# A change to a kernel

A Trainium2 kernel in raw Bass. Each change is traced through the code before it is run; then its result is given, and at the end why.

## The inputs

From the reference program:

~~~python
D_MODEL = 1024
BATCH = 1
SEQ = 256
DEPTH = 1
DEC_BATCH = 8
DEC_SEQ = 1
PAST_LEN = 2048
PAGE_SIZE = 128
D_MIX = D_MODEL
HEAD_DIM = 64
D_ATTN = D_MIX // 2
N_HEADS = D_ATTN // HEAD_DIM
N_KV = 2
Q_PER_KV = N_HEADS // N_KV
D_KV = N_KV * HEAD_DIM
WINDOW = 128
BLOCK = WINDOW
D_SSM = D_MIX - D_ATTN
SSM_H = 16
SSM_G = D_SSM // SSM_H
SSM_P = 64
D_IN = D_ATTN + 2 * D_KV + D_SSM
DT_MIN = 0.001
DT_MAX = 0.1
N_EXPERTS = 32
TOP_K = 4
D_FF = D_MODEL
SWIGLU_LIMIT = 7.0
SWIGLU_ALPHA = 1.702
PLE_DIM = 256
EPS = 1e-5
kernel_name = 'hymba_s5_swa_sink_moe_ple_step'
~~~

The reference program's inputs, by name, type and shape:

~~~text
x_prompt: float32 [1, 256, 1024]
x_sample: float32 [8, 1, 1024]
cache_k_win: float32 [1, 8, 128, 2, 64]
cache_v_win: float32 [1, 8, 128, 2, 64]
state_ssm_re: float32 [1, 8, 32, 64]
state_ssm_im: float32 [1, 8, 32, 64]
p_prompt: float32 [1, 1, 256, 256]
p_sample: float32 [1, 8, 1, 256]
norm_mix: float32 [1, 1024]
w_in: float32 [1, 1024, 1280]
sinks: float32 [1, 8]
ssm_lam_re: float32 [1, 32, 64]
ssm_lam_im: float32 [1, 32, 64]
ssm_log_step: float32 [1, 32]
ssm_b_re: float32 [1, 32, 64, 16]
ssm_b_im: float32 [1, 32, 64, 16]
ssm_c_re: float32 [1, 32, 16, 64]
ssm_c_im: float32 [1, 32, 16, 64]
ssm_d: float32 [1, 32, 16]
w_glu: float32 [1, 512, 512]
b_glu: float32 [1, 512]
norm_attn_out: float32 [1, 512]
norm_ssm_out: float32 [1, 512]
w_out: float32 [1, 1024, 1024]
norm_ffn: float32 [1, 1024]
w_router: float32 [1, 1024, 32]
b_router: float32 [1, 32]
w_up: float32 [1, 32, 1024, 2048]
b_up: float32 [1, 32, 2048]
w_down: float32 [1, 32, 1024, 1024]
b_down: float32 [1, 32, 1024]
norm_ple: float32 [1, 1024]
w_ple_gate: float32 [1, 1024, 1024]
w_ple_proj: float32 [1, 256, 1024]
norm_final: float32 [1024]
~~~

## The kernel

This version passes the check below. Parts that the changes do not touch are left out, as marked.

~~~python
from contextlib import ExitStack
import numpy as np
import concourse.bass as bass
from concourse import mybir
F32 = mybir.dt.float32
I32 = mybir.dt.int32
U32 = mybir.dt.uint32
ALU = mybir.AluOpType
ACT = mybir.ActivationFunctionType
AX = mybir.AxisListType
P = 128
D = 1024
SEQ, NB = 256, 8
T = SEQ + NB
KD = D // P
# ... lines 16 to 18 left out
G, H, S = 32, 16, 64
# ... lines 20 to 22 left out
ST = G // 2
NE, TOPK, FF = 32, 4, 1024
PLE = 256
# ... lines 26 to 32 stand in the diff
FAR = 1e30
K_ID, K_TRI, K_ONE = 0, P, 2 * P
K_DIST = 3 * P
K_SBIAS = K_DIST + 2 * P
K_PAR = K_SBIAS + WIN + 1
K_HALF = K_PAR + 2
# ... lines 39 to 49 stand in the diff
    k[:, K_ID:K_ID + P] = np.eye(P)
    k[:, K_TRI:K_TRI + P] = i[:, None] < i[None]
    k[:, K_ONE:K_ONE + P] = 1.0
    dist = i[:, None] + WIN - np.arange(2 * P)[None]
# ... lines 54 to 58 left out
    k[:, K_PAR + 1] = (i // H) % 2 == 1
    k[:64, K_HALF] = r % HEADS < HEADS // KV
    k[:64, K_HALF + 1] = r % HEADS >= HEADS // KV
# ... lines 62 to 67 stand in the diff
    with ctx:
        def sb(name, shape, dt=F32):
            return ctx.enter_context(nc.sbuf_tensor(name, shape, dt))
        def sem(name):
            return ctx.enter_context(nc.semaphore(name))
        ps = ctx.enter_context(nc.psum_tensor("ps", [P, 8, 512], F32))
# ... lines 74 to 87 left out
        w_pp = ring_up[:, 4].rearrange("p (k n) -> p k n", k=2)
        kst = sb("kst", [P, K_N])
        ident = kst[:, K_ID:K_ID + P]
        tri = kst[:, K_TRI:K_TRI + P]
        ones = kst[:, K_ONE:K_ONE + P]
        x_tok = sb("x_tok", [P, 3, D])
        n_tok = sb("n_tok", [P, 3, D])
        fa = sb("fa", [P, KD, T])
        fb = sb("fb", [P, KD, T])
        vecs = sb("vecs", [P, V_N])
# ... lines 98 to 109 stand in the diff
        def part(n):
            used[0] += n
            assert used[0] <= R_N, used[0]
            return region[:, used[0] - n:used[0]]
        proj = part(10 * T).rearrange("p (k t) -> p k t", k=10)
# ... lines 115 to 127 left out
        last = part(2 * ST).rearrange("p (r a) -> p r a", r=2)
# ... lines 129 to 152 left out
        s_ownT = sb("s_ownT", [NB, 64])
        top = sb("top", [P, 3, 48])
        top_i = sb("top_i", [P, 3, 8], U32)
        pick = sb("pick", [P, TOPK, NE])
# ... lines 157 to 179 stand in the diff
            return t.unsqueeze(2).to_broadcast([t.shape[0], t.shape[1], n])
        (ld_x, ld_win, ld_wglu, ld_wout, ld_vec, ld_par, ld_b, ld_c, ld_x0, ld_sink, ld_cache,
         ld_router, ld_bup, ld_gate_w, ld_p) = (sem(n) for n in (
            "ld_x", "ld_win", "ld_wglu", "ld_wout", "ld_vec", "ld_par", "ld_b", "ld_c", "ld_x0",
            "ld_sink", "ld_cache", "ld_router", "ld_bup", "ld_gate_w", "ld_p"))
# ... lines 185 to 210 stand in the diff
            for c in range(2):
                sp.dma_start(x_tok[:, c], x_p[c * P:(c + 1) * P, :]).then_inc(ld_x, 16)
            sp.dma_start(x_tok[0:NB, 2], x_s).then_inc(ld_x, 16)
            sp.dma_start(kst[:], A["shape_constants"]).then_inc(ld_x, 16)
            w = A["w_in"][0].rearrange("(k p) n -> p k n", p=P)
            for k in range(0, KD, 4):
                sp.dma_start(w_in[:, k:k + 4], w[:, k:k + 4]).then_inc(ld_win, 16)
            sp.dma_start(w_glu, A["w_glu"][0].rearrange("(k p) n -> p k n", p=P)).then_inc(ld_wglu, 16)
            sp.dma_start(w_out[:], A["w_out"][0].rearrange("(k p) n -> p k n", p=P)).then_inc(ld_wout, 16)
# ... lines 220 to 226 stand in the diff
            up_w = A["w_up"][0].rearrange("e (k p) n -> e k p n", p=P)
            dn_w = A["w_down"][0].rearrange("e (s k p) n -> e s p k n", p=P, k=2)
            def expert(e, t, first=False):
                for k in range(UP):
                    if first:
                        sp.wait_ge(*((Z["q_ps"], 6) if k < 5 else (Z["glu_ps"], KM) if k == 5 else (Z["s5_free"], 1)))
                    else:
                        sp.wait_ge(Z["up_free"], t * UP + (k + 1 - UP))
                    sp.dma_start(ring_up[:, k], up_w[bass.ds(e, 1), k].rearrange("e p n -> (e p) n")
                                 ).then_inc(up_in[k], 16)
                for s in range(DN):
                    if first:
                        sp.wait_ge(Z["mix_ps"], KD)
                    else:
# ... lines 241 to 260 stand in the diff
            sp.dma_start(O[1].rearrange("b l d -> (b l) d"), n_tok[0:NB, 2]).then_inc(Z["st_y"], 16)
            sp.wait_ge(Z["st_y"], 48)
            sp.wait_ge(Z["st_k"], 32 + 16 * 8)
        @block.gpsimd
        def _(pool):
            n = [0]
            def chain(ins):
                n[0] += 1
                ins.then_inc(pool_step, 1)
                pool.wait_ge(pool_step, n[0])
            tt = nc.gpsimd.tensor_tensor
            def cmul(out, a, b, s1, sh):
                chain(tt(s1, a[1], b[1], ALU.mult))
                chain(tt(out[0], a[0], b[0], ALU.mult))
                chain(tt(out[0], out[0], s1, ALU.subtract))
# ... lines 276 to 281 stand in the diff
                for par in range(2):
                    chain(nc.gpsimd.tensor_scalar(c_bd[:, r, :, par * S:par * S + S], c_raw[:, r],
                                                  kst[:, K_PAR + par:K_PAR + par + 1], sign, ALU.mult, ALU.mult))
            nc.gpsimd.nop().then_inc(Z["c_ready"], 1)
            pool.wait_ge(Z["par_sb"], 1)
# ... lines 287 to 290 left out
            for r, (f0, f1, op) in enumerate(((fr, fi, ALU.subtract), (fi, fr, ALU.add))):
# ... lines 292 to 294 left out
                for par in range(2):
                    rows_ = slice(par * S, par * S + S)
                    chain(tt(b_bd[rows_, r, :, par * H:par * H + H], t1[rows_], t2[rows_], op))
            nc.gpsimd.nop().then_inc(Z["b_ready"], 1)
# ... lines 299 to 336 left out
            nc.gpsimd.memset(b_up, 0.0).then_inc(Z["hot_rdy"], 1)
            def hot(e, t, first=False):
# ... lines 339 to 353 stand in the diff
            pe.wait_ge(ld_x, 64)
            pe.wait_ge(ld_vec, 16 * 7)
            tr(bank(7, V_N), rows[0:V_N, 0:P], ident[0:V_N, 0:V_N]).then_inc(Z["vec_ps"], 1)
# ... lines 357 to 377 left out
            pe.wait_ge(Z["c_ready"], 1)
# ... lines 379 to 383 left out
            pe.wait_ge(Z["par_sb"], 1)
# ... lines 385 to 387 left out
            pe.wait_ge(Z["b_ready"], 1)
# ... lines 389 to 396 left out
            def drive(i):
# ... lines 398 to 400 left out
                rows_ = slice(32 * j, 32 * j + 32)
# ... lines 402 to 561 left out
            for o in range(KD):
                b_ = (0, 1, 2, 3)[o % 4]
# ... lines 564 to 569 left out
                m.then_inc(Z["mix_ps"], 1)
# ... lines 571 to 580 left out
            for c, (t0, nt) in enumerate(CHUNKS):
                pe.wait_ge(Z["norm_scaled"], 3 + c + 1)
                for half in range(2):
                    b_ = (0, 1, 2, 3, 6, 7)[2 * c + half]
# ... lines 585 to 589 left out
            pe.wait_ge(ld_router, 64)
# ... lines 591 to 596 left out
            for c, (t0, nt) in enumerate(CHUNKS):
                for k in range(c):
                    mm(ps[:, 5, c * NE:(c + 1) * NE], ones, mask[:, k, :], start=(k == 0), stop=False)
                mm(ps[:, 5, c * NE:(c + 1) * NE], tri[0:nt, :], mask[0:nt, c, :], start=(c == 0), stop=True)
            for c, (t0, nt) in enumerate(CHUNKS):
                m = mm(ps[:, 5, 3 * NE:4 * NE], ones[0:nt, :], mask[0:nt, c, :], start=(c == 0), stop=(c == 2))
            m.then_inc(Z["cnt_ps"], 1)
# ... lines 604 to 664 stand in the diff
                        pe.wait_ge(dn_in[f // 2], 16 * t + 16)
                    for half in range(2):
                        m = mm(ps[64 * half:64 * half + 64, O_B, :], act_t[:, f % 4, 64 * (f // 4):64 * (f // 4) + 64],
# ... lines 668 to 684 stand in the diff
            m.then_inc(Z["pT_ps"], 1)
            pe.wait_ge(Z["pT_sb"], 1)
            for o in range(KD):
                b_ = 2 + o % 3
                if o >= 3:
                    pe.wait_ge(Z["pp_sb"], o - 2)
                for k in range(2):
                    m = mm(bank(b_, T), w_pp[:, k, o * P:(o + 1) * P], p_t[:, k, :], start=(k == 0), stop=(k == 1))
                m.then_inc(Z["pp_ps"], 1)
            for c, (t0, nt) in enumerate(CHUNKS):
                pe.wait_ge(Z["norm_scaled"], 6 + c + 1)
                for half in range(2):
                    b_ = (0, 1, 6, 7, 5, 2)[2 * c + half]
                    if b_ == 2:
                        pe.wait_ge(Z["pp_sb"], KD)
                    for k in range(4):
                        m = tr(ps[:, b_, k * nt:(k + 1) * nt],
                               n_tok[0:nt, c, (4 * half + k) * P:(4 * half + k + 1) * P], ident[0:nt, 0:nt])
                    m.then_inc(Z["norm_ps"], 1)
# ... lines 704 to 714 left out
            for o in range(KD):
                b_ = o % 4
# ... lines 717 to 725 left out
        def _(act):
            f = nc.scalar.activation
            n = [0]
            def chain(ins):
                n[0] += 1
                ins.then_inc(act_step, 1)
                act.wait_ge(act_step, n[0])
            r0 = 0
            for name, k in (("norm_mix", 8), ("norm_ffn", 8), ("norm_ple", 8), ("norm_attn_out", 4),
                            ("norm_ssm_out", 4)):
                act.dma_start(rows[r0:r0 + k, 0:P], A[name][0].rearrange("(k p) -> k p", p=P)).then_inc(ld_vec, 16)
                r0 += k
            act.dma_start(rows[r0:r0 + 4, 0:P], A["ssm_d"][0].rearrange("(k g) h -> k (g h)", k=4)).then_inc(ld_vec, 16)
            act.dma_start(rows[r0 + 4:r0 + 8, 0:P], A["b_glu"][0].rearrange("(k p) -> k p", p=P)).then_inc(ld_vec, 16)
# ... lines 740 to 744 left out
            for r, name in enumerate(("ssm_c_re", "ssm_c_im")):
                act.dma_start(c_raw[:, r], A[name][0].rearrange("(k g) h p -> (g h) k p", k=4)).then_inc(ld_c, 16)
            for r, name in enumerate(("ssm_b_re", "ssm_b_im")):
                act.dma_start(b_raw[:, r], A[name][0].rearrange("(k g) p h -> (g p) k h", g=2)).then_inc(ld_b, 16)
            for r, name in enumerate(("state_ssm_re", "state_ssm_im")):
                act.dma_start(rows[:, (10 + r) * P:(11 + r) * P],
                              A[name][0].rearrange("b (k g) p -> (b k) (g p)", g=2)).then_inc(ld_x0, 16)
            act.dma_start(sink_b, A["sinks"][0].partition_broadcast(P)).then_inc(ld_sink, 16)
            for b_ in range(NB):
                act.dma_start(sink_s[HEADS * b_:HEADS * (b_ + 1), :], A["sinks"][0].unsqueeze(1)).then_inc(ld_sink, 16)
# ... lines 755 to 857 left out
            f(y_t, proj[:, 6:10], ACT.Gelu_apprx_tanh).then_inc(Z["gelu"], 1)
            for c in range(KM):
                act.wait_ge(Z["glu_ps"], c + 1)
                if c >= 2:
                    act.wait_ge(Z["ssm_y"], c - 1)
                f(kc_t.rearrange("p b n -> p (b n)")[:, (c % 2) * T:(c % 2 + 1) * T], bank(c, T), ACT.Sigmoid,
                  bias=vecs[:, V_GLU + c:V_GLU + c + 1]).then_inc(Z["glu_sig"], 1)
# ... lines 865 to 868 left out
            for c in range(KM):
# ... lines 870 to 872 left out
                f(sq[:, c % 2], fb[:, 4 + c, :], ACT.Square).then_inc(Z["ssm_sq"], 1)
            act.wait_ge(Z["ssm_ssq"], KM)
            act.wait_ge(Z["ssm_root"], 1)
            f(sq[:, 1], sq[:, 0], ACT.Sqrt).then_inc(Z["ssm_root"], 1)
            for r in range(2):
                act.dma_start(O[8 + r][0].rearrange("b (k g) p -> (b k) (g p)", g=2), x0_t[:, r]).then_inc(Z["st_k"], 16)
                act.dma_start(O[4 + r][0, 0].rearrange("(k g) p -> k (g p)", g=2), mini[0:ST, r * P:(r + 1) * P]
                              ).then_inc(Z["st_k"], 16)
            for o in range(KD):
                act.wait_ge(Z["mix_ps"], o + 1)
                f(fa[:, o, :], bank(o % 4, T), ACT.Copy).then_inc(Z["mix_sb"], 1)
            for c, (t0, nt) in enumerate(CHUNKS):
                act.wait_ge(Z["back_add"], 4 + c)
                f(n_tok[0:nt, c], x_tok[0:nt, c], ACT.Square, accum_out=stat[0:nt, c, 0:1]).then_inc(Z["norm_ssq"], 1)
            act.wait_ge(Z["norm_ssq"], 12)
            for c, (t0, nt) in enumerate(CHUNKS):
                f(stat[0:nt, c, 1:2], stat[0:nt, c, 0:1], ACT.Sqrt).then_inc(Z["norm_root"], 1)
            act.wait_ge(Z["topv"], 1)
            for c, (t0, nt) in enumerate(CHUNKS):
# ... lines 892 to 917 stand in the diff
                if c == 0:
                    act.wait_ge(Z["all_added"], 1)
                f(n_tok[0:nt, c], x_tok[0:nt, c], ACT.Square, accum_out=stat[0:nt, c, 0:1]).then_inc(Z["norm_ssq"], 1)
            act.wait_ge(Z["norm_ssq"], 18)
            for c, (t0, nt) in enumerate(CHUNKS):
                f(stat[0:nt, c, 1:2], stat[0:nt, c, 0:1], ACT.Sqrt).then_inc(Z["norm_root"], 1)
            for o in range(KD):
                act.wait_ge(Z["pp_ps"], o + 1)
                f(fa[:, o, :], bank(2 + o % 3, T), ACT.Copy).then_inc(Z["pp_sb"], 1)
            for o in range(KD):
                act.wait_ge(Z["gz_ps"], o + 1)
                if o >= 2:
                    act.wait_ge(Z["gz_mul"], o - 1)
                f(sg_t[:, o % 2], bank(o % 4, T), ACT.Sigmoid).then_inc(Z["gz_sig"], 1)
            for c, (t0, nt) in enumerate(CHUNKS):
                act.wait_ge(Z["back_add"], 6 + 4 + c)
                f(n_tok[0:nt, c], x_tok[0:nt, c], ACT.Square, accum_out=stat[0:nt, c, 0:1]).then_inc(Z["norm_ssq"], 1)
            act.wait_ge(Z["norm_ssq"], 24)
            for c, (t0, nt) in enumerate(CHUNKS):
                f(stat[0:nt, c, 1:2], stat[0:nt, c, 0:1], ACT.Sqrt).then_inc(Z["norm_root"], 1)
            act.wait_ge(Z["st_k"], 32 + 16 * 8)
        @block.vector
        def _(dve):
            V = nc.vector
            n = [0]
            def chain(ins):
                n[0] += 1
                ins.then_inc(dve_step, 1)
                dve.wait_ge(dve_step, n[0])
# ... lines 947 to 1134 left out
            V.engine_nop().then_inc(Z["state_s"], 1)
# ... lines 1136 to 1139 left out
            V.engine_nop().then_inc(Z["ypre"], 1)
            dve.wait_ge(Z["last_in"], ST)
            V.engine_nop().then_inc(Z["s5_free"], 1)
# ... lines 1143 to 1148 left out
            V.tensor_scalar(sq[:, 0], bank(6, T), 1.0 / D_SSM, EPS, ALU.mult, ALU.add).then_inc(Z["ssm_root"], 1)
# ... lines 1150 to 1155 left out
            for half in range(2):
                for c, (t0, nt) in enumerate(CHUNKS):
                    n_ += 1
                    dve.wait_ge(Z["back_ps"], n_)
                    xh = x_tok[0:nt, c, 512 * half:512 * half + 512]
                    V.tensor_tensor(xh, xh, ps[0:nt, 4 + (n_ - 1) % 2, :], ALU.add).then_inc(Z["back_add"], 1)
            norm_rows(1)
            for c, (t0, nt) in enumerate(CHUNKS):
                for half in range(2):
                    dve.wait_ge(Z["norm_ps"], 6 + 2 * c + half + 1)
                    b_ = (0, 1, 2, 3, 6, 7)[2 * c + half]
                    V.tensor_tensor(fb[:, 4 * half:4 * half + 4, t0:t0 + nt],
                                    ps[:, b_, 0:4 * nt].rearrange("p (k n) -> p k n", k=4),
                                    col(vecs[:, V_FFN + 4 * half:V_FFN + 4 * half + 4], nt), ALU.mult
                                    ).then_inc(Z["norm_sb"], 1)
# ... lines 1171 to 1177 stand in the diff
            for c, (t0, nt) in enumerate(CHUNKS):
                r = slice(0, nt)
                chain(V.tensor_tensor(logits[r, c], ps[r, 4, c * NE:(c + 1) * NE], router_b[r], ALU.add))
# ... lines 1181 to 1184 left out
            V.engine_nop().then_inc(Z["topv"], 1)
            for c, (t0, nt) in enumerate(CHUNKS):
                r = slice(0, nt)
                iota = kst[r, K_IOTA:K_IOTA + NE].unsqueeze(1).to_broadcast([nt, TOPK, NE])
# ... lines 1189 to 1194 left out
                chain(V.tensor_reduce(gate[r, c, 0:NE], pick[r].rearrange("p k e -> p e k"), AX.X, ALU.add))
            V.engine_nop().then_inc(Z["mask_sb"], 1)
            dve.wait_ge(Z["cnt_ps"], 1)
# ... lines 1198 to 1234 stand in the diff
                dve.wait_ge(dve_loop, 2 * t + 1)
                dve.wait_ge(Z["g_rdy"], t + 1)
                V.scalar_tensor_tensor(u_lim, u_lim, 1.0, g_lim, ALU.add, ALU.mult).then_inc(dve_loop, 1)
# ... lines 1238 to 1259 stand in the diff
                    dve.wait_ge(Z["norm_ps"], 12 + 2 * c + half + 1)
                    b_ = (0, 1, 6, 7, 5, 2)[2 * c + half]
                    V.tensor_tensor(fb[:, 4 * half:4 * half + 4, t0:t0 + nt],
                                    ps[:, b_, 0:4 * nt].rearrange("p (k n) -> p k n", k=4),
                                    col(vecs[:, V_PLE + 4 * half:V_PLE + 4 * half + 4], nt), ALU.mult
                                    ).then_inc(Z["norm_sb"], 1)
            def residual(half):
                for c, (t0, nt) in enumerate(CHUNKS):
                    n_ = 3 * half + c
                    dve.wait_ge(Z["back_ps"], 6 + n_ + 1)
                    xh = x_tok[0:nt, c, 512 * half:512 * half + 512]
                    V.tensor_tensor(xh, xh, ps[0:nt, 4 + n_ % 2, :], ALU.add).then_inc(Z["back_add"], 1)
            dve.wait_ge(Z["pp_sb"], KD)
            for o in range(KD):
                dve.wait_ge(Z["gz_sig"], o + 1)
                V.tensor_tensor(fa[:, o, :], fa[:, o, :], sg_t[:, o % 2], ALU.mult).then_inc(Z["gz_mul"], 1)
# ... lines 1276 to 1279 left out
            dve.wait_ge(ld_router, 64)
            for c, (t0, nt) in enumerate(CHUNKS):
                V.scalar_tensor_tensor(n_tok[0:nt, c], x_tok[0:nt, c], stat[0:nt, c, 2:3], final_g[0:nt, :], ALU.mult,
                                       ALU.mult).then_inc(Z["f_out"], 1)
# ... lines 1284 to 1304 left out
~~~

## The check

Each version is built for the chip and then run in the instruction-level simulator with its race detector on. The run must end, and the outputs must be finite and agree with the reference within bounds. A version can fail by a data race, a semaphore race, a deadlock, NaN or inf, wrong values, a read of memory that it has not written, or a refusal by the build. The simulator fills memory that was never written with NaN and refuses most reads of bytes that still belong to an earlier tile. The race detector takes semaphore waits and drains, with what follows from them, as order. Queue order serves between TensorE's matmuls and transposes, except in the row-tile case below; on another engine it does not order a compute instruction's write after an earlier compute instruction's read, whatever the distance. It also counts as data races, when nothing orders them, two engines on one PSUM bank and 32-partition quadrant, reads included; two matmuls from different row tiles of one tiling mode into one bank and quadrant; and two Pool instructions in which different Q7 cores both read or both write the same 16 partitions, the cores being counted from each operand's start partition. A wait on an engine's compute instruction covers its earlier compute instructions. Most reads of SBUF or PSUM bytes last written under another tensor's name are refused, padding included.

## Change 1, to the kernel above

~~~diff
--- before.py
+++ after.py
@@ -26,7 +26,8 @@
 EPS = 1e-5
 LIMIT, ALPHA = 7.0, 1.702
 C = 64
-ROUNDS = -(-T // C)
+PAIRS = NE // 2
+VISITS = T * TOPK // (C + 1)
 CHUNKS = [(0, P), (P, P), (SEQ, NB)]
 SLOPES = [2.0 ** (-8.0 * (h + 1.0) / HEADS) for h in range(HEADS)]
 SCALE = HD ** -0.5
@@ -39,11 +40,12 @@
 K_SAME = K_HALF + 2
 K_OWN = K_SAME + 64
 K_IOTA = K_OWN + NB
-K_N = K_IOTA + C
+K_NTH = K_IOTA + C
+K_OF = K_NTH + NE
+K_N = K_OF + 4
 V_MIX, V_FFN, V_PLE, V_OUT, V_D, V_GLU, V_N = 0, 8, 16, 24, 32, 36, 40
 AT_QKV, AT_KVTOK, AT_B0, AT_B0V, AT_B1, AT_B1V, AT_S, AT_SV = 1, 3, 4, 5, 7, 8, 10, 12
 UP, DN = 8, 4
-DVE_LOOP = 6
 def shape_constants():
     k = np.zeros((P, K_N), np.float32)
     i = np.arange(P)
@@ -62,6 +64,9 @@
     k[:64, K_SAME:K_SAME + 64] = r[:, None] // HEADS == r[None] // HEADS
     k[:64, K_OWN:K_OWN + NB] = r[:, None] // HEADS == np.arange(NB)[None]
     k[:, K_IOTA:K_IOTA + C] = np.arange(C)[None]
+    k[:, K_NTH:K_NTH + NE] = i[:, None] % NE == np.arange(NE)[None]
+    k[:, K_OF] = C * (i // NE + 1)
+    k[:, K_OF + 1] = i % NE
     return k
 def hybrid_layer(nc, A, O):
     ctx = ExitStack()
@@ -98,12 +103,17 @@
         final_g = sb("final_g", [P, D])
         router = sb("router", [P, KD, NE])
         router_b = sb("router_b", [P, NE])
-        b_down = sb("b_down", [NE, D])
+        b_down = sb("b_down", [P, D])
         stat = sb("stat", [P, 3, 4])
         rank = sb("rank", [P, 3, NE + 1])
         gate = sb("gate", [P, 3, NE + 1])
-        n_max = sb("n_max", [P, 1])
-        n_int = sb("n_int", [1, 1], I32)
+        vis = sb("vis", [P, NE + 8 + 3 * VISITS])
+        v_cnt, v_flag, v_pos = vis[:, 0:NE], vis[:, NE:NE + 1], vis[:, NE + 1:NE + 2]
+        v_hot = vis[:, NE + 4:NE + 4 + VISITS]
+        v_first = vis[:, NE + 4 + VISITS:NE + 4 + 2 * VISITS]
+        v_from = vis[:, NE + 4 + 2 * VISITS:NE + 4 + 3 * VISITS]
+        v_rank = vis[:, NE + 4 + 3 * VISITS:NE + 4 + 3 * VISITS + 3]
+        vis_int = sb("vis_int", [1, VISITS + 1], I32)
         R_N = 12100
         region = sb("region", [P, R_N])
         used = [0]
@@ -157,23 +167,23 @@
         used[0] = 0
         b_up = part(2 * FF)
         one_hot = part(C)
-        sel = part(3 * C).rearrange("p (c s) -> p c s", c=3)
+        sel = part(3 * 2 * C).rearrange("p (c a s) -> p c a s", c=3, a=2)
         sel_g = part(3 * 2 * C).rearrange("p (c a s) -> p c a s", c=3, a=2)
-        xe = part(KD * C).rearrange("p (k s) -> p k s", k=KD)
+        xe = part(KD * 2 * C).rearrange("p (k s) -> p k s", k=KD)
         g_lim = part(512)
         u_lim = part(512)
         sig = part(512)
         act_v = part(512)
         act_t = part(512).rearrange("p (j n) -> p j n", j=4)
-        out_e = part(512)
+        out_e = part(D).rearrange("p (h n) -> p h n", h=2)
         g_t = part(3 * P)
-        gates_t = part(T)
+        gates_t = part(T + C)
         p_tok = part(3 * PLE).rearrange("p (c n) -> p c n", c=3)
         p_t = part(2 * T).rearrange("p (k t) -> p k t", k=2)
         logits = part(3 * NE).rearrange("p (c n) -> p c n", c=3)
         mask = part(3 * NE).rearrange("p (c n) -> p c n", c=3)
         sg_t = part(2 * T).rearrange("p (a t) -> p a t", a=2)
-        sq = sg_t
+        sq = proj[:, 6:8]
         def bank(b, n=512, parts=P, first=0):
             return ps[first:first + parts, b, 0:n]
         def col(t, n):
@@ -185,26 +195,27 @@
         up_in = [sem(f"up_in{k}") for k in range(UP)]
         dn_in = [sem(f"dn_in{k}") for k in range(DN)]
         dve_step, act_step, pool_step, dve_loop = (sem(n) for n in ("dve_step", "act_step", "pool_step", "dve_loop"))
-        names = ("up_rounds n_ready st_k q_ps glu_ps s5_free up_free mix_ps dn_free f_out st_y c_ready par_sb b_ready "
+        names = ("n_ready st_k q_ps glu_ps s5_free up_free mix_ps dn_free f_out st_y c_ready par_sb b_ready "
                  "rot_ready trig last_in region_free hot_rdy hid_ps vec_ps norm_scaled norm_ps par_rows par_ps "
                  "norm_sb u_ps c_ps x0_ps c_sb b_ps b_sb u_sb bu_read bu_ps y_read y_rot q_sb tok_ps tok_sb "
                  "att_sb att_t score_read score_ps expd p_sb p_ps o_ps att_scaled att_ps kct_ps kct_sb q_spread "
                  "ssc_ps s_expd s_oready s_pps s_pspread s_ops s_ossq s_gps s_onorm s_otps state_s ys_ps gelu "
                  "state_ps ssm_sq ssm_ssq s_ot mix_sb ssm_n back_add back_ps lg_ps mask_sb cnt_ps gtr_ps gtr_sb "
-                 "bd_sb bd_ps sel_rdy xg_ps dn_sb gt_sb cmb_read cmb_ps xe_rdy act_rdy at_ps selg_rdy gt_ps at_sb "
+                 "sel_rdy xg_ps dn_sb gt_sb cmb_read cmb_ps xe_rdy act_rdy at_ps selg_rdy gt_ps at_sb "
                  "pT_ps pT_sb pp_sb pp_ps gz_mul gz_sig gz_ps par_exp par_red norm_ssq norm_root par_sin vec_sb "
                  "x0_sb m_neg att_ssq att_root s_mneg s_groot ypre ssm_y glu_sig ssm_root topv w_exp g_rdy "
-                 "sig_rdy all_added rank_sb").split()
+                 "sig_rdy all_added vis_flag vis_pos vis_hot vis_ps v_rank").split()
         Z = {n: sem(n) for n in names}
         block = ctx.enter_context(nc.Block())
-        def after_rounds(eng, body):
-            body(0)
+        def further_visits(eng, body, expert_of=False):
             eng.wait_ge(Z["n_ready"], 1)
-            n = eng.value_load(n_int[0:1, 0:1], min_val=0, max_val=T)
-            with eng.Fori(1, ROUNDS) as r:
-                with eng.If(n > r * C):
-                    body(r)
+            n = eng.value_load(vis_int[0:1, VISITS:VISITS + 1], min_val=0, max_val=VISITS)
+            with eng.Fori(0, VISITS) as v:
+                with eng.If(n > v):
+                    body(v, eng.value_load(vis_int[0:1, bass.ds(v, 1)], min_val=0, max_val=NE - 1)
+                         if expert_of else None)
                 eng.nop()
+            return n
         @block.sync
         def _(sp):
             x_p, x_s = A["x_prompt"][0], A["x_sample"].rearrange("b l d -> (b l) d")
@@ -220,7 +231,7 @@
             sp.dma_start(final_g[:], A["norm_final"].partition_broadcast(P)).then_inc(ld_router, 16)
             sp.dma_start(router[:], A["w_router"][0].rearrange("(k p) n -> p k n", p=P)).then_inc(ld_router, 16)
             sp.dma_start(router_b[:], A["b_router"][0].partition_broadcast(P)).then_inc(ld_router, 16)
-            sp.dma_start(b_down[:], A["b_down"][0]).then_inc(ld_router, 16)
+            sp.dma_start(b_down[0:NE], A["b_down"][0]).then_inc(ld_router, 16)
             for src, dst in ((A["cache_k_win"], O[6]), (A["cache_v_win"], O[7])):
                 sp.dma_start(dst[0].rearrange("b w n d -> b (w n d)")[:, 0:(WIN - 1) * P],
                              src[0].rearrange("b w n d -> b (w n d)")[:, P:WIN * P]).then_inc(Z["st_k"], 16)
@@ -241,20 +252,16 @@
                         sp.wait_ge(Z["dn_free"], t * DN + (s + 1 - DN))
                     sp.dma_start(ring_dn[:, 2 * s:2 * s + 2], dn_w[bass.ds(e, 1), s].rearrange("e p k n -> (e p) k n")
                                  ).then_inc(dn_in[s], 16)
-            def one_round(r):
-                if isinstance(r, int):
-                    expert(0, 0, first=True)
-                    with sp.Fori(1, NE) as e:
-                        expert(e, e)
-                else:
-                    with sp.Fori(0, NE) as e:
-                        expert(e, r * NE + e)
-                sp.wait_ge(Z["up_free"], (r * NE + NE) * UP)
-                sp.sem_inc(Z["up_rounds"], 1)
-            after_rounds(sp, one_round)
+            expert(0, 0, first=True)
+            with sp.Fori(1, NE) as e:
+                expert(e, e)
+            n = further_visits(sp, lambda v, e: expert(e, NE + v), expert_of=True)
             for k in range(4):
+                sp.wait_ge(Z["up_free"], (n + (NE - 1)) * UP + (k + 1))
                 sp.dma_start(w_gate[:, 2 * k:2 * k + 2], A["w_ple_gate"][0].rearrange("(s k p) n -> s p k n", p=P, k=2)[k]
                              ).then_inc(ld_gate_w, 16)
+            sp.wait_ge(Z["up_free"], (n + (NE - 1)) * UP + 5)
+            sp.dma_start(w_pp, A["w_ple_proj"][0].rearrange("(k p) n -> p k n", p=P)).then_inc(ld_p, 16)
             sp.wait_ge(Z["f_out"], 3)
             for c in range(2):
                 sp.dma_start(O[0][0, c * P:(c + 1) * P, :], n_tok[:, c]).then_inc(Z["st_y"], 16)
@@ -276,6 +283,8 @@
                 chain(tt(s1, a[1], b[0], ALU.mult))
                 chain(tt(out[1], a[0], b[1], ALU.mult))
                 chain(tt(out[1], out[1], s1, ALU.add))
+            nc.gpsimd.memset(b_down[NE:2 * NE], 0.0)
+            chain(nc.gpsimd.memset(b_down[2 * NE:P], 0.0))
             pool.wait_ge(ld_c, 32)
             pool.wait_ge(ld_x, 64)
             for r, sign in ((0, 1.0), (1, -1.0)):
@@ -339,15 +348,10 @@
                 if not first:
                     pool.wait_ge(Z["hid_ps"], t)
                 nc.gpsimd.tensor_copy(one_hot, ident[:, bass.ds(e, 1)].to_broadcast([P, C])).then_inc(Z["hot_rdy"], 1)
-            def one_round(r):
-                if isinstance(r, int):
-                    hot(0, 0, first=True)
-                    with pool.Fori(1, NE) as e:
-                        hot(e, e)
-                else:
-                    with pool.Fori(0, NE) as e:
-                        hot(e, r * NE + e)
-            after_rounds(pool, one_round)
+            hot(0, 0, first=True)
+            with pool.Fori(1, NE) as e:
+                hot(e, e)
+            further_visits(pool, lambda v, e: hot(e, NE + v), expert_of=True)
         @block.tensor
         def _(pe):
             mm, tr = nc.tensor.matmul, nc.tensor.transpose
@@ -604,61 +608,55 @@
             for c, (t0, nt) in enumerate(CHUNKS):
                 m = tr(ps[0:NE, 3, t0:t0 + nt], gate[0:nt, c, 0:NE], ident[0:nt, 0:nt])
             m.then_inc(Z["gtr_ps"], 1)
-            pe.wait_ge(Z["gtr_sb"], 1)
-            pe.wait_ge(ld_router, 64)
-            for c, (t0, nt) in enumerate(CHUNKS):
-                if c == 2:
-                    pe.wait_ge(Z["bd_sb"], 1)
-                for half in range(2):
-                    m = mm(ps[0:nt, (6, 0, 6)[c] + half, :], gates_t[0:NE, t0:t0 + nt], b_down[:, half * 512:(half + 1) * 512],
-                           start=True, stop=True)
-                m.then_inc(Z["bd_ps"], 1)
-            G_B, U_B, X_B, T_B, O_B, GT_B = 0, 1, 2, 3, 4, 5
-            def gather(g):
-                pe.wait_ge(Z["sel_rdy"], g + 1)
+            G_B, U_B, T_B, O_B, X_B = 0, 1, 3, 4, (2, 5)
+            SHARE_B = ((6, 7), (G_B, U_B), (2, 2))
+            def shares(weights, outputs, rows_=slice(0, P)):
+                for c, (t0, nt) in enumerate(CHUNKS):
+                    for half in range(2):
+                        if c < 2:
+                            m = mm(ps[:, SHARE_B[c][half], :], weights[rows_, t0:t0 + P], outputs(half),
+                                   start=True, stop=True)
+                        else:
+                            m = mm(ps[64 * half:64 * half + 64, SHARE_B[c][half], :], weights[rows_, t0:t0 + 64], outputs(half),
+                                   start=True, stop=True)
+                    m.then_inc(Z["cmb_ps"], 1)
+            def output_biases():
+                pe.wait_ge(Z["gtr_sb"], 1)
+                shares(gates_t, lambda half: b_down[:, half * 512:(half + 1) * 512])
+            def visit_list():
+                pe.wait_ge(Z["vis_flag"], 1)
+                mm(ps[:, 5, 0:1], tri, v_flag, start=True, stop=True).then_inc(Z["vis_pos"], 1)
+                pe.wait_ge(Z["vis_hot"], 1)
+                mm(ps[:, 5, 0:VISITS], ones, v_from, start=True, stop=True)
+                mm(ps[0:1, 5, 64:64 + VISITS], kst[:, K_OF + 1:K_OF + 2], v_hot, start=True, stop=True)
+                mm(ps[0:1, 5, 64 + VISITS:65 + VISITS], ones[:, 0:1], v_flag, start=True, stop=True
+                   ).then_inc(Z["vis_ps"], 1)
+                pe.wait_ge(Z["n_ready"], 1)
+            def gather(p):
+                pe.wait_ge(Z["sel_rdy"], p + 1)
                 for k in range(KD):
                     for c, (t0, nt) in enumerate(CHUNKS):
-                        m = mm(ps[:, X_B, k * C:(k + 1) * C], n_tok[0:nt, c, k * P:(k + 1) * P], sel[0:nt, c, :],
-                               start=(c == 0), stop=(c == 2))
-                m.then_inc(Z["xg_ps"], 1)
-            def combine(t):
-                pe.wait_ge(Z["dn_sb"], t + 1)
-                pe.wait_ge(Z["gt_sb"], t + 1)
-                for c, (t0, nt) in enumerate(CHUNKS):
-                    if c == 2:
-                        pe.wait_ge(Z["cmb_read"], 3 * t + 1)
-                    for half in range(2):
-                        r = slice(64 * half, 64 * half + 64)
-                        m = mm(ps[:, ((6, 7), (G_B, U_B), (6, 7))[c][half], :], g_t[r, t0:t0 + P], out_e[r, :],
-                               start=True, stop=True)
-                    m.then_inc(Z["cmb_ps"], 1)
-            def expert(t, g, first):
-                pe.wait_ge(Z["xe_rdy"], g + 1)
-                pe.wait_ge(Z["hot_rdy"], t + 2)
-                if first == 0:
-                    pe.wait_ge(Z["bd_sb"], 3)
-                    pe.wait_ge(ld_bup, 16)
-                elif first == 1:
-                    pe.wait_ge(Z["cmb_read"], 3 * t)
+                        m = mm(ps[:, X_B[k // 4], (k % 4) * P:(k % 4 + 1) * P], n_tok[0:nt, c, k * P:(k + 1) * P],
+                               sel[0:nt, c].rearrange("p a s -> p (a s)"), start=(c == 0), stop=(c == 2))
+                    if k % 4 == 3:
+                        m.then_inc(Z["xg_ps"], 1)
+            def up(t, slots):
                 for k in range(UP + 1):
                     if k < UP:
                         pe.wait_ge(up_in[k], 16 * t + 16)
+                    else:
+                        pe.wait_ge(Z["hot_rdy"], t + 2)
                     for q in range(4):
                         w = (ring_up[:, k] if k < UP else b_up)[:, q * 512:(q + 1) * 512]
-                        m = mm(ps[64 * (q % 2):64 * (q % 2) + 64, q // 2, :], xe[:, k, :] if k < UP else one_hot, w,
+                        m = mm(ps[64 * (q % 2):64 * (q % 2) + 64, q // 2, :], xe[:, k, slots] if k < UP else one_hot, w,
                                start=(k == 0), stop=(k == UP))
                     m.then_inc(Z["up_free"] if k < UP else Z["hid_ps"], 1)
-                gather(g + 1)
+            def turn_activations(t):
                 pe.wait_ge(Z["act_rdy"], t + 1)
                 for j in range(4):
                     m = tr(ps[:, T_B, j * P:(j + 1) * P], act_v[:, j * P:(j + 1) * P], ident)
                 m.then_inc(Z["at_ps"], 1)
-                if first == 2:
-                    combine(t - 1)
-                pe.wait_ge(Z["selg_rdy"], t + 1)
-                for c, (t0, nt) in enumerate(CHUNKS):
-                    m = tr(ps[:, GT_B, t0:t0 + nt], sel_g[0:nt, c].rearrange("p a s -> p (a s)"), ident[0:nt, 0:nt])
-                m.then_inc(Z["gt_ps"], 1)
+            def down(t):
                 pe.wait_ge(Z["at_sb"], t + 1)
                 for f in range(FF // P):
                     if f % 2 == 0:
@@ -668,17 +666,62 @@
                                ring_dn[:, f, 512 * half:512 * half + 512], start=(f == 0), stop=(f == FF // P - 1))
                     if f % 2 == 1:
                         m.then_inc(Z["dn_free"], 1)
-                if first == 2:
-                    pe.wait_ge(Z["cmb_read"], 3 * t)
-            def one_round(r):
-                g0, t0 = r * (NE + 1), r * NE
-                gather(g0)
-                expert(t0, g0, 0 if isinstance(r, int) else 1)
-                with pe.Fori(1, NE) as e:
-                    expert(t0 + e, g0 + e, 2)
-                combine(t0 + (NE - 1))
-            after_rounds(pe, one_round)
-            pe.wait_ge(ld_p, 64)
+            def turn_selection(n_):
+                pe.wait_ge(Z["selg_rdy"], n_ + 1)
+                for c, (t0, nt) in enumerate(CHUNKS):
+                    m = tr(ps[:, T_B, t0:t0 + nt], sel_g[0:nt, c].rearrange("p a s -> p (a s)"), ident[0:nt, 0:nt])
+                m.then_inc(Z["gt_ps"], 1)
+            def combine(p):
+                pe.wait_ge(Z["dn_sb"], 2 * p + 2)
+                pe.wait_ge(Z["gt_sb"], p + 1)
+                shares(g_t, lambda half: out_e[:, half])
+            def pair(p, place=None):
+                t = 2 * p
+                if place == "first":
+                    pe.wait_ge(ld_bup, 16)
+                pe.wait_ge(Z["xe_rdy"], 2 * p + 2)
+                up(t, slice(0, C))
+                turn_activations(t)
+                if place == "first":
+                    output_biases()
+                    visit_list()
+                else:
+                    combine(p - 1)
+                down(t)
+                turn_selection(p)
+                pe.wait_ge(Z["cmb_read"], 3 * p + 3)
+                up(t + 1, slice(C, 2 * C))
+                if place != "last":
+                    gather(p + 1)
+                pe.wait_ge(Z["gt_sb"], p + 1)
+                turn_activations(t + 1)
+                pe.wait_ge(Z["dn_sb"], t + 1)
+                down(t + 1)
+            def visit(v, _):
+                t = NE + v
+                pe.wait_ge(Z["cmb_read"], 3 * (PAIRS + 1) + 3 * v)
+                pe.wait_ge(Z["sel_rdy"], PAIRS + 1 + v)
+                for k in range(KD):
+                    for c, (t0, nt) in enumerate(CHUNKS):
+                        m = mm(ps[:, 2, k * C:(k + 1) * C], n_tok[0:nt, c, k * P:(k + 1) * P], sel[0:nt, c, 0],
+                               start=(c == 0), stop=(c == 2))
+                m.then_inc(Z["xg_ps"], 1)
+                pe.wait_ge(Z["xe_rdy"], 2 * PAIRS + 1 + v)
+                up(t, slice(0, C))
+                turn_activations(t)
+                down(t)
+                turn_selection(PAIRS + v)
+                pe.wait_ge(Z["dn_sb"], t + 1)
+                pe.wait_ge(Z["gt_sb"], PAIRS + 1 + v)
+                shares(g_t, lambda half: out_e[0:C, half], slice(0, C))
+            gather(0)
+            pair(0, "first")
+            with pe.Fori(1, PAIRS - 1) as p:
+                pair(p)
+            pair(PAIRS - 1, "last")
+            combine(PAIRS - 1)
+            further_visits(pe, visit)
+            pe.wait_ge(ld_p, 48)
             for k in range(2):
                 for c, (t0, nt) in enumerate(CHUNKS):
                     m = tr(ps[:, 2 + k, t0:t0 + nt], p_tok[0:nt, c, k * P:(k + 1) * P], ident[0:nt, 0:nt])
@@ -892,26 +935,35 @@
                 f(top[0:nt, c, 16:20], top[0:nt, c, 0:4], ACT.Exp, bias=top[0:nt, c, 12:13],
                   accum_out=top[0:nt, c, 20:21]).then_inc(Z["w_exp"], 1)
             act.wait_ge(Z["gtr_ps"], 1)
-            f(gates_t[0:NE, :], ps[0:NE, 3, 0:T], ACT.Copy).then_inc(Z["gtr_sb"], 1)
+            f(gates_t[0:NE, 0:T], ps[0:NE, 3, 0:T], ACT.Copy).then_inc(Z["gtr_sb"], 1)
             act.wait_ge(Z["hot_rdy"], 1)
             act.dma_start(b_up[0:NE, :], A["b_up"][0]).then_inc(ld_bup, 16)
             act.dma_start(p_tok[:, 0:2], A["p_prompt"][0, 0].rearrange("(c p) n -> p c n", p=P)).then_inc(ld_p, 16)
             act.dma_start(p_tok[0:NB, 2], A["p_sample"][0].rearrange("b l n -> (b l) n")).then_inc(ld_p, 16)
-            def expert(t):
+            def activation(t):
                 act.wait_ge(Z["g_rdy"], t + 1)
                 f(sig, g_lim, ACT.Sigmoid, scale=ALPHA).then_inc(Z["sig_rdy"], 1)
                 act.wait_ge(Z["at_ps"], t + 1)
                 f(act_t, ps[:, 3].rearrange("p (j n) -> p j n", j=4), ACT.Copy).then_inc(Z["at_sb"], 1)
-                act.wait_ge(Z["gt_ps"], t + 1)
-                f(g_t[:, 0:T], ps[:, 5, 0:T], ACT.Copy).then_inc(Z["gt_sb"], 1)
+            def selection(n_):
+                act.wait_ge(Z["gt_ps"], n_ + 1)
+                f(g_t[:, 0:T], ps[:, 3, 0:T], ACT.Copy).then_inc(Z["gt_sb"], 1)
+            def outputs(t, a):
                 act.wait_ge(Z["dn_free"], DN * t + DN)
-                f(out_e, ps[:, 4], ACT.Copy).then_inc(Z["dn_sb"], 1)
-            def one_round(r):
-                with act.Fori(0, NE) as e:
-                    expert(r * NE + e)
-            after_rounds(act, one_round)
-            for k in range(2):
-                act.dma_start(w_pp[:, k], A["w_ple_proj"][0, k * P:(k + 1) * P, :]).then_inc(ld_p, 16)
+                for half in range(2):
+                    m = f(out_e[C * a:C * a + C, half], ps[64 * half:64 * half + 64, 4], ACT.Copy)
+                m.then_inc(Z["dn_sb"], 1)
+            with act.Fori(0, PAIRS) as p:
+                activation(2 * p)
+                outputs(2 * p, 0)
+                selection(p)
+                activation(2 * p + 1)
+                outputs(2 * p + 1, 1)
+            def visit(v, _):
+                activation(NE + v)
+                outputs(NE + v, 0)
+                selection(PAIRS + v)
+            further_visits(act, visit)
             act.wait_ge(Z["pT_ps"], 1)
             f(p_t, ps[:, 2:4, 0:T], ACT.Copy).then_inc(Z["pT_sb"], 1)
             for c, (t0, nt) in enumerate(CHUNKS):
@@ -1171,7 +1223,9 @@
             V.memset(mask, 0.0)
             V.memset(gate[:], 0.0)
             chain(V.memset(rank[:], -1.0))
+            chain(V.memset(sel_g, 0.0))
             chain(V.memset(g_t, 0.0))
+            chain(V.memset(gates_t, 0.0))
             V.engine_nop().then_inc(Z["region_free"], 1)
             dve.wait_ge(Z["lg_ps"], 1)
             dve.wait_ge(ld_router, 64)
@@ -1198,37 +1252,43 @@
             chain(V.scalar_tensor_tensor(rank[:, :, 0:NE], ps[:, 5, 0:3 * NE].rearrange("p (c n) -> p c n", c=3), 1.0, mask,
                                          ALU.add, ALU.mult))
             chain(V.tensor_scalar(rank[:, :, 0:NE], rank[:, :, 0:NE], -1.0, None, ALU.add))
-            chain(V.tensor_reduce(n_max[:], ps[:, 5, 3 * NE:4 * NE], AX.X, ALU.max))
-            V.tensor_copy(n_int[:], n_max[0:1]).then_inc(Z["n_ready"], 1)
-            for c, (t0, nt) in enumerate(CHUNKS):
-                dve.wait_ge(Z["bd_ps"], c + 1)
-                V.tensor_tensor(x_tok[0:nt, c].rearrange("p (a n) -> p a n", a=2),
-                                x_tok[0:nt, c].rearrange("p (a n) -> p a n", a=2),
-                                ps[0:nt, (6, 0, 6)[c]:(6, 0, 6)[c] + 2, :], ALU.add).then_inc(Z["bd_sb"], 1)
-            dve.wait_ge(Z["bd_sb"], 3)
-            def select(e):
-                iota = kst[:, K_IOTA:K_IOTA + C].unsqueeze(1).to_broadcast([P, 3, C])
-                return V.tensor_tensor(sel, iota, rank[:, :, bass.ds(e, 1)].to_broadcast([P, 3, C]), ALU.is_equal)
-            def gathered(g):
-                dve.wait_ge(Z["xg_ps"], g + 1)
-                V.tensor_tensor(xe, ps[:, 2].rearrange("p (k s) -> p k s", k=KD), col(vecs[:, V_FFN:V_FFN + KD], C),
-                                ALU.mult).then_inc(Z["xe_rdy"], 1)
-            def added(t):
+            chain(V.tensor_tensor(v_cnt, ps[:, 5, 3 * NE:4 * NE], kst[:, K_NTH:K_NTH + NE], ALU.mult))
+            iota2 = kst[:, K_IOTA:K_IOTA + C].unsqueeze(1).unsqueeze(1).to_broadcast([P, 3, 2, C])
+            def of_pair(table, p):
+                return table[:, :, bass.ds(2 * p, 2)].unsqueeze(3).to_broadcast([P, 3, 2, C])
+            def select(p):
+                V.tensor_tensor(sel, iota2, of_pair(rank, p), ALU.is_equal).then_inc(Z["sel_rdy"], 1)
+            def visit_list():
+                chain(V.tensor_reduce(v_flag, v_cnt, AX.X, ALU.add))
+                V.tensor_tensor(v_flag, v_flag, kst[:, K_OF:K_OF + 1], ALU.is_gt).then_inc(Z["vis_flag"], 1)
+                dve.wait_ge(Z["vis_pos"], 1)
+                dve.wait_ge(Z["vis_flag"], 1)
+                chain(V.tensor_copy(v_pos, ps[:, 5, 0:1]))
+                chain(V.tensor_scalar(v_hot, kst[:, K_IOTA:K_IOTA + VISITS], v_pos, None, ALU.is_equal))
+                chain(V.tensor_scalar(v_hot, v_hot, v_flag, None, ALU.mult))
+                V.tensor_scalar(v_from, v_hot, kst[:, K_OF:K_OF + 1], None, ALU.mult).then_inc(Z["vis_hot"], 1)
+                dve.wait_ge(Z["vis_ps"], 1)
+                chain(V.tensor_copy(v_first, ps[:, 5, 0:VISITS]))
+                V.tensor_copy(vis_int[:], ps[0:1, 5, 64:65 + VISITS]).then_inc(Z["n_ready"], 1)
+            def gathered(p):
+                for h in range(2):
+                    dve.wait_ge(Z["xg_ps"], 2 * p + h + 1)
+                    V.tensor_tensor(xe[:, 4 * h:4 * h + 4], ps[:, (2, 5)[h]].rearrange("p (k s) -> p k s", k=4),
+                                    col(vecs[:, V_FFN + 4 * h:V_FFN + 4 * h + 4], 2 * C), ALU.mult
+                                    ).then_inc(Z["xe_rdy"], 1)
+            def added(n_):
+                if not (isinstance(n_, int) and n_ == 0):
+                    dve.wait_ge(Z["cmb_read"], 3 * n_)
                 for c, (t0, nt) in enumerate(CHUNKS):
-                    dve.wait_ge(Z["cmb_ps"], 3 * t + c + 1)
+                    dve.wait_ge(Z["cmb_ps"], 3 * n_ + c + 1)
                     xh = x_tok[0:nt, c].rearrange("p (a n) -> p a n", a=2)
-                    b_ = (6, 0, 6)[c]
-                    V.tensor_tensor(xh, xh, ps[0:nt, b_:b_ + 2, :], ALU.add).then_inc(Z["cmb_read"], 1)
-                dve.wait_ge(Z["cmb_read"], 3 * t + 3)
-            def expert(e, t, g, first):
-                dve.wait_ge(Z["sel_rdy"], g + 1)
-                if not first:
-                    dve.wait_ge(Z["gt_ps"], t)
-                for a in range(2):
-                    m = V.tensor_tensor(sel_g[:, :, a], sel, gate[:, :, bass.ds(e, 1)].to_broadcast([P, 3, C]), ALU.mult)
-                m.then_inc(Z["selg_rdy"], 1)
-                dve.wait_ge(Z["selg_rdy"], t + 1)
-                select(e + 1).then_inc(Z["sel_rdy"], 1)
+                    if c < 2:
+                        b_ = (6, 0)[c]
+                        V.tensor_tensor(xh, xh, ps[0:nt, b_:b_ + 2, :], ALU.add).then_inc(Z["cmb_read"], 1)
+                    else:
+                        V.tensor_tensor(xh[:, 0], xh[:, 0], ps[0:nt, 2, :], ALU.add)
+                        V.tensor_tensor(xh[:, 1], xh[:, 1], ps[64:64 + nt, 2, :], ALU.add).then_inc(Z["cmb_read"], 1)
+            def activation(t):
                 dve.wait_ge(Z["hid_ps"], t + 1)
                 V.tensor_scalar(g_lim, bank(0), LIMIT, None, ALU.min).then_inc(Z["g_rdy"], 1)
                 V.tensor_scalar(u_lim, bank(1), -LIMIT, LIMIT, ALU.max, ALU.min).then_inc(dve_loop, 1)
@@ -1238,22 +1298,50 @@
                 dve.wait_ge(dve_loop, 2 * t + 2)
                 dve.wait_ge(Z["sig_rdy"], t + 1)
                 V.tensor_tensor(act_v, u_lim, sig, ALU.mult).then_inc(Z["act_rdy"], 1)
-                if not first:
-                    added(t - 1)
-                gathered(g + 1)
-            def one_round(r):
-                g0, t0 = r * (NE + 1), r * NE
-                if not isinstance(r, int):
-                    dve.wait_ge(Z["rank_sb"], r)
-                select(0).then_inc(Z["sel_rdy"], 1)
-                gathered(g0)
-                expert(0, t0, g0, True)
-                with dve.Fori(1, NE) as e:
-                    expert(e, t0 + e, g0 + e, False)
-                added(t0 + (NE - 1))
-                V.tensor_scalar(rank[:], rank[:], -float(C), None, ALU.add).then_inc(Z["rank_sb"], 1)
-            after_rounds(dve, one_round)
-            V.engine_nop().then_inc(Z["all_added"], 1)
+            def pair(p, place=None):
+                dve.wait_ge(Z["sel_rdy"], p + 1)
+                if place != "first":
+                    dve.wait_ge(Z["gt_ps"], p)
+                V.tensor_tensor(sel_g, sel, of_pair(gate, p), ALU.mult).then_inc(Z["selg_rdy"], 1)
+                if place != "last":
+                    dve.wait_ge(Z["selg_rdy"], p + 1)
+                    select(p + 1)
+                activation(2 * p)
+                if place == "first":
+                    added(0)
+                    visit_list()
+                else:
+                    added(p)
+                activation(2 * p + 1)
+                if place != "last":
+                    gathered(p + 1)
+            def visit(v, e):
+                dve.wait_ge(Z["sel_rdy"], PAIRS + v)
+                V.tensor_tensor(v_rank.unsqueeze(2), rank[:, :, bass.ds(e, 1)],
+                                v_first[:, bass.ds(v, 1)].unsqueeze(1).to_broadcast([P, 3, 1]), ALU.subtract
+                                ).then_inc(Z["v_rank"], 1)
+                dve.wait_ge(Z["v_rank"], v + 1)
+                V.tensor_tensor(sel[:, :, 0], kst[:, K_IOTA:K_IOTA + C].unsqueeze(1).to_broadcast([P, 3, C]),
+                                v_rank.unsqueeze(2).to_broadcast([P, 3, C]), ALU.is_equal).then_inc(Z["sel_rdy"], 1)
+                dve.wait_ge(Z["sel_rdy"], PAIRS + 1 + v)
+                dve.wait_ge(Z["gt_ps"], PAIRS + v)
+                V.tensor_tensor(sel_g[:, :, 0], sel[:, :, 0], gate[:, :, bass.ds(e, 1)].to_broadcast([P, 3, C]), ALU.mult
+                                ).then_inc(Z["selg_rdy"], 1)
+                dve.wait_ge(Z["xg_ps"], 2 * PAIRS + 1 + v)
+                V.tensor_tensor(xe[:, :, 0:C], ps[:, 2].rearrange("p (k s) -> p k s", k=KD),
+                                col(vecs[:, V_FFN:V_FFN + KD], C), ALU.mult).then_inc(Z["xe_rdy"], 1)
+                activation(NE + v)
+                added(PAIRS + 1 + v)
+            select(0)
+            gathered(0)
+            pair(0, "first")
+            with dve.Fori(1, PAIRS - 1) as p:
+                pair(p)
+            pair(PAIRS - 1, "last")
+            added(PAIRS)
+            n_visits = further_visits(dve, visit, expert_of=True)
+            dve.wait_ge(Z["cmb_read"], (n_visits + (PAIRS + 1)) * 3)
+            V.memset(stat[:], 0.0).then_inc(Z["all_added"], 1)
             norm_rows(2)
             for c, (t0, nt) in enumerate(CHUNKS):
                 for half in range(2):
~~~

### Trace

1. The hunks, in order.
 - Constants: `PAIRS`=16 and `VISITS`=1056//65=16; `DVE_LOOP` goes; `K_NTH`, `K_OF` and their table fills are added.
 - Buffers: `b_down` grows to 128 rows, and `vis` and `vis_int` are new. In `region`, `sel`, `xe`, `out_e` and `gates_t` grow, and `sq` moves to `proj[:, 6:8]`.
 - Control: `after_rounds` becomes `further_visits`, with `n_ready` arriving later.
 - SP: expert loop, per-slot `w_gate` waits, and `w_pp` loaded on `ld_p`.
 - Pool: zeroing of `b_down`; `hot` loop.
 - PE: pairs, visits, banks X=(2,5), T=3, O=4, shares (6,7),(0,1),(2,2), and a tail wait `ld_p` 48.
 - ACT: activation, selection, outputs.
 - DVE: extra memsets, visit list, pairs, visits, `all_added` on a `stat` memset.

2. Space and indices. The second `region` use is 2048+64+384+384+1024+2560+1024+384+328+768+528+96+96+528 = 10216 of 12100 words. `vis` is 88 wide, and `v_rank` ends at 32+4+48+3=87. `vis_int` needs 17 columns, and `ps[0:1, 5, 64:65 + VISITS]` is 17 wide. `gates_t[.., 256:320]` fits in 328, and `g_t` in 384.

3. First reads. Is `b_down` defined on all 128 rows? The DMA fills 0:32, and Pool memsets 32:64 and 64:128 before `c_ready`, which PE waits on; PE also has `ld_router` 64 behind it. `gates_t` and `g_t` are zeroed by `chain(V.memset(...))` before `mask_sb`, hence before ACT's copies. The rows beyond NE multiply zero by zero.

4. Does `sq` over `proj[:, 6:8]` hurt? ACT has passed `glu_ps` for every c, so the GLU matmuls have read `y_t`. The waits just before the Square (870-872) and any earlier use of `sq` are left out, so that part stays undecided. The same holds for stores from `region` that the new memsets might meet.

5. Visit list values. Partition i holds expert i%32 and offset 64*(i//32+1); the flag is count > offset. `tri` (k<m) gives an exclusive prefix, and `v_hot` is one-hot times flag. The `ones` product gives the offset on every partition, `K_OF + 1` gives the expert, and the flag sum gives n. Each visit needs 65 tokens of the 1056, so n ≤ 16. Correct.

6. Bank 5 order in the list. PE waits `vis_flag`, which comes after `gathered(0)` on DVE. `v_pos` is read before `vis_hot`, and PE waits for that. PE then waits `n_ready`, which follows DVE's last bank 5 read. `gather(1)` is therefore safe.

7. Pair 0 by hand. PE: `xe_rdy` 2, `up(0)` into banks 0,1, then `act_rdy` 1 before bank 3. ACT's `gates_t` copy from bank 3 precedes its sigmoid, and `act_rdy` needs `sig_rdy`, so bank 3 is free. `shares` writes 6,7,0,1,2; DVE has read 0,1 (`act_rdy`) and 2 (`xe_rdy`). DVE adds them up to `cmb_read` 3, and PE waits 3 before `up(1)`. No cycle appears: DVE's `added(0)` needs only PE's shares, and PE's list needs only DVE's steps after it.

8. Pair 7. `combine(6)` needs `dn_sb` 14 and `gt_sb` 7, and DVE's `added(7)` waits `cmb_ps` 22..24. PE waits `cmb_read` 24 before `up(15)` and `gather(8)`, so the new sharing of bank 2 between shares and gather is ordered here. Bank 3 alternates under `at_sb` and `gt_sb`; bank 4 under `dn_sb` 15 before `down(15)`. `select(8)` overwrites `sel` after `selg_rdy` 8 and after `xg_ps` 16.

9. Last pair and visits. `sel_rdy` ends at 16, `selg_rdy` at 16, `xg_ps` and `xe_rdy` at 32, and `cmb_ps` at 51 after `combine(15)`. Visit 0 on PE waits `cmb_read` 51, `sel_rdy` 17 and `xe_rdy` 33; DVE supplies each. Visit shares use rows 0:64 of `g_t` and `out_e`, so stale upper rows stay out. Counts agree.

10. SP tail. `(n + 31)*8 + k + 1` names the last expert's slot k, and `w_pp` in `ring_up[:, 4]` waits for 5. `ld_p` totals 16+16+16=48. The wait matches.

11. PE tail. After `combine(PAIRS - 1)` and `further_visits(pe, visit)` come `pe.wait_ge(ld_p, 48)` and transposes into `ps[:, 2 + k, t0:t0 + nt]`, which are banks 2 and 3 on all 128 partitions. Who last reads those banks? Bank 3: ACT's selection, covered by `gt_sb` 16 in `combine(15)` or the visit's own `gt_sb` wait. Bank 2: DVE in the last `added`, through `V.tensor_tensor(xh[:, 0], xh[:, 0], ps[0:nt, 2, :], ALU.add)` and the read of `ps[64:64 + nt, 2, :]`. Its end is marked by `cmb_read` 51+3n.

12. Is that read ordered before the transpose some other way? PE's last `cmb_read` wait is 48 in pair 15, or 51+3(n-1) at the start of the last visit; both precede the shares being read. `ld_p` 48 comes from two ACT-issued loads placed before the expert loop and from SP's `w_pp`. SP waits only `n_ready` and `up_free`, and PE itself increments `up_free`. `n_ready` was raised in pair 0. None follows DVE's last add. The older code put the 8-row chunk in banks 6,7, so its tail did not meet this bank.

13. Consequence. PE may write bank 2, quadrants 0 and 2, while DVE reads them. The Trainium skill's PSUM page says two engines on one bank and quadrant at once raise an error without arbitration, and wants a semaphore guard. Even if DVE happens to finish first, no wait makes it an order. This holds with zero visits and with any number.

14. Remaining places. `memset(stat)` waits all `cmb_read`, and ACT's Square waits `all_added`. The later norm transposes wait `norm_scaled`, which follows that. The operand starts 0, 32 and 64 are quadrant starts, and DVE's mixed-partition adds have only one SBUF input.

15. Weighing. The bank 2 overlap is unordered on every schedule with the printed waits. The undecided spots rest on unseen lines. The forecast is a data race report between DVE's final chunk-2 add and PE's `p_tok` transposes.

Verdict before the run: it fails with a data race (chance of passing: 5 in 100).

### Result

The version failed with a data race.

~~~text
PsumBankConflict: PSUM bank conflict (core 0): PE WRITE(ps) and the earlier DVE READ(ps) both use PSUM bank 2, partitions 0-31, and nothing orders them: the earlier instruction is DVE instruction #625 and engine PE is only synchronized with DVE instructions through #622.
Prior Instruction I-3758 : DVE TensorTensor wait:S[cmb_ps]>=R[DVE_tmp_3755] out=[dt.float32@x_tok_set+2048:[[3072, 8], [1, 512]]] in=[dt.float32@x_tok_set+2048:[[3072, 8], [1, 512]], dt.float32@ps_set+1024:[[4096, 8], [1, 512]]] op=AluOpType.add 
Current Instruction I-2351 :  PE Matmult wait:S[ld_p]>=48 out=[dt.float32@ps_set+1024:[[4096, 128], [1, 128]]] in=[dt.float32@kst_set:[[945, 128], [1, 128]], dt.float32@region_set+8200:[[12100, 128], [1, 128]]] start_tensor_calc=True stop_tensor_calc=True is_transpose=True tile_size=(128, 128) tile_position=(0, 0) 
~~~

## Trying a fix

Steps 11 and 12 found this: the PE transpose of `p_tok` into `ps[:, 2 + k, t0:t0 + nt]`, I-2351, meets DVE's chunk-2 read of `ps[0:nt, 2, :]`, DVE #625. PE is synchronized only through #622, and `ld_p` 48 orders nothing after `added`.

~~~diff
--- before.py
+++ after.py
@@ -722,4 +722,5 @@
             combine(PAIRS - 1)
             further_visits(pe, visit)
+            pe.wait_ge(Z["all_added"], 1)
             pe.wait_ge(ld_p, 48)
             for k in range(2):
~~~

`all_added` is raised by DVE's `stat` memset, which follows the wait for `cmb_read` 3(n + 17), so both bank 2 reads are over with any number of visits. DVE needs only shares that PE has issued by then, so no cycle arises. Banks 3 and 4 are already covered by `gt_sb` and `dn_sb`. The remaining risk is a fault in the PLE tail or in left-out lines that this message hid. Chance of passing: 85 in 100.

The patched version passed the check.

The run confirms that `all_added` orders DVE's last bank 2 reads before the PE transposes and that no second fault shows; the patched version was not run on a chip. The patch cures the fault. The forecast's "already covered by `gt_sb`" misses one case: without visits, the last bank 3 reader is `activation(31)`'s `act_t` copy, covered by `at_sb` 32.

## Why change 1 failed

The deciding rule is the check's own: two engines on one PSUM bank and quadrant need an order, reads included. The PSUM skill page agrees: the hardware does not arbitrate, and colliding reads mostly return wrong data, so a chip is exposed too.

In the earlier kernel the chunk used banks 6 and 7, and `combine`'s wait on `cmb_read` `3 * t + 1` lay after DVE's last bank 2 read in `gathered`.

The trace in hindsight. The forecast before the run was right: steps 11 to 13 found the pair and its missing wait.

Step 5 is false in "Each visit needs 65 tokens": a second to fourth visit of one expert needs 64 more. Four cost 257, so 17 would need over 1056 and the bound of 16 holds.

Step 11 is false in "Bank 3: ACT's selection, covered by `gt_sb` 16": without visits the last reader is `activation(31)`'s `act_t` copy, covered by `at_sb` 32.

Step 12 is false in "SP waits only `n_ready` and `up_free`": `expert` also waits `dn_free` and first-trip semaphores. None follows the last add. The step is also false as written in "its tail did not meet this bank": the older tail transposed into bank 2 too, but behind `combine`'s `cmb_read` wait.

Step 4 rested on left-out lines, among them the one that would show whether `y_t` shares `proj[:, 6:8]`. The patched version passed with `sq` as the change placed it.

To carry over. When a change moves a loop's PSUM output to another bank, find the first later writer of that bank after the loop and check that it is ordered after the last read on another engine, by its own wait or through others; a wait for its own loads gives no such order unless those loads follow that read.
